# A change to a kernel

A Trainium2 kernel in Tile. Each change is traced through the code before it is run; then its result is given, and at the end why.

## The inputs

From the reference program:

~~~python
D_MODEL = 4096
BATCH = 1
SEQ = 256
DEPTH = 1
N_MIXERS = 2
N_HEADS = 32
HEAD_DIM = D_MODEL // N_HEADS
ATT_WIDTH = N_HEADS * HEAD_DIM
CONV_WIDTH = D_MODEL
CONV_GROUPS = 32
CONV_K = 3
Q_BLOCK = 128
RMS_EPS = 1e-6
kernel_name = "hybrid_stickbreak_shortconv_trunk"
_drawn_inputs = setup_inputs
def setup_inputs(seed: int = 0) -> dict:
    key = jax.random.key(seed)
    ks = jax.random.split(key, 10)
    f32 = jnp.float32
    nrm = lambda k, shape, fan_in: jax.random.normal(k, shape, f32) * (fan_in ** -0.5)
    gain = lambda k: 1.0 + 0.02 * jax.random.normal(k, (D_MODEL,), f32)
    return {
        "x": jax.random.normal(ks[0], (BATCH, SEQ, D_MODEL), f32),
        "norm_attn": gain(ks[1]),
        "w_in_attn": nrm(ks[2], (D_MODEL, 4 * ATT_WIDTH), D_MODEL),
        "w_out_attn": nrm(ks[3], (ATT_WIDTH, D_MODEL), ATT_WIDTH),
        "norm_conv": gain(ks[4]),
        "w_in_conv": nrm(ks[5], (D_MODEL, 4 * CONV_WIDTH), D_MODEL),
        "conv_w": nrm(ks[6], (CONV_K, CONV_WIDTH), CONV_K),
        "w_out_conv": nrm(ks[7], (CONV_WIDTH, D_MODEL), CONV_WIDTH),
        "final_norm": gain(ks[8]),
    }
def setup_inputs(seed=0):
    import zlib
    import numpy as np
    out = dict(_drawn_inputs(seed))
    spreads = {}
    factors = {'norm_attn': 4.925, 'final_norm': 2.829}
    for name, (base, spread) in spreads.items():
        noise = np.random.default_rng([zlib.crc32(name.encode()), seed]).standard_normal(out[name].shape)
        drawn = base * np.exp(spread * noise) if base else spread * noise
        out[name] = __import__('jax').numpy.asarray(drawn.astype(out[name].dtype))
    for name, factor in factors.items():
        out[name] = (out[name] * factor).astype(out[name].dtype)
    return out
~~~

## The kernel

This version passes the check below. Parts that the changes do not touch are left out, as marked.

~~~python
import heapq
import math
from contextlib import ExitStack
import concourse.bass as bass
import concourse.tile as tile
from concourse import mybir
from concourse._compat import with_exitstack
from concourse.masks import make_identity
F32 = mybir.dt.float32
F32R = mybir.dt.float32r
BF16 = mybir.dt.bfloat16
AF = mybir.ActivationFunctionType
ALU = mybir.AluOpType
AX = mybir.AxisListType
PSUM = bass.MemoryType.PSUM
DRAM = bass.MemoryType.DRAM
P = 128
S = 256
D = 4096
H = 32
NT = S // P
KC = D // P
CW = 256
HG = CW // P
NB = D // CW
W = 2 * CW
NJ = D // W
KT = 2
NS = KC // KT
EPS = 1e-6
RUNS = {"e": (4, 8), "c": (4, 4), "g": (2, 8)}
BEHIND_OTHERS = ("ccc", "ecc", "eee", "eee", "eee", "eee", "cce")
IN_STEP = ("cce", "ecc")
BEHIND = {("turn", 0): ("eee", "eee")}
WARM, IDLE = 10, 640
SEVEN = (1, 2, 3, 5, 6, 7, 9, 10, 11, 13, 14)
SEVEN_OUT = (1, 2, 5, 7, 9, 10, 11, 13, 14)
TABLE = 1400
SOONER = 1.5
LATE, LATE_ADD = 1600, 2200
RAW_BUFS = 7
HIGHS = 7
LOWS = 5
ROWS = 3
SINGLES = 2
LAST_STEPS = (0, 1, 3, 2, 4, 6, 5, 13, 7, 8, 9, 14, 10, 11, 12, 15)
EIGHT_LAST = (11, 13, 14)
KEPT = 5
LAST_ORDER = (5, 4, 2, 3)
SPREAD = (10, 1.0)
HEADS_AHEAD = 0
SUMS_LATER = 2
H_LATER = 3
GAIN_LATER = 30.0
ON_SCALAR = ((1, 3, 5), (1, 3))
AHEAD, SUMS_AHEAD = 6.0, 3.0
BLOCKS_LATER = 2
FORMS_BEHIND = 3
PLAIN = {"C11": 1, "C21": 6, "C12": 7, "C22": 3}
PLAIN_FORMS = ("A11", "A21", "A12", "A22")
EIGHT_FORMS = PLAIN_FORMS + ("D1", "D2")
SEVEN_FORMS = ("A11", "S3", "A12", "A22", "S1", "S4", "S2")
PLACES = {f: k for forms in (SEVEN_FORMS, EIGHT_FORMS) for k, f in enumerate(forms)}
BOTH, SECOND = slice(0, 2), slice(1, 2)
SEVEN_PARTS = (
    (0, BOTH, ((1, "A11", 0), (2, "A12", 1))),
    (1, SECOND, ((3, "S4", 0),)),
    (1, BOTH, ((7, "S3", 0), (5, "S1", 1))),
    (0, BOTH, ((6, "S2", 0), (4, "A22", 1))),
)
EIGHT_PARTS = (
    (0, BOTH, ((2, "A11", 0), (2, "A12", 1), (4, "A21", 0), (4, "A22", 1))),
    (1, BOTH, ((5, "A21", 0), (5, "A22", 1), (3, "D1", 0), (3, "D2", 1))),
)
def plain_part(k, one, two):
    return k, BOTH, ((one, "A11", 0), (two, "A21", 0), (one, "A12", 1), (two, "A22", 1))
def vector_ns(n):
    return 67 + 1.0417 * n
def scalar_ns(n):
    return 98 + n / 1.2
def tensor_ns(n):
    return 0.4167 * n + 8.5 if n > 128 else 109.0
class Plan:
    TAIL = {"tensor": 190, "vector": 114, "scalar": 125, "gpsimd": 50, "sync": 50}
    LEAD = 195
    class Engine:
        def __init__(self, tc, engine):
            self.tc, self.engine = tc, engine
        def __getattr__(self, name):
            def call(*args, **kw):
                return self.tc.keep_in_program_order(getattr(self.engine, name)(*args, **kw))
            return call
    def __init__(self, tc):
        self.now, self.serial, self.events = 0.0, 0, []
        self.free = dict.fromkeys(self.TAIL, 0.0)
        self.waiting = {e: [] for e in self.TAIL}
        self.told, self.asleep = {}, {}
        self.rings, self.moved = {}, 0.0
        self.here = 0.0
        for name in self.TAIL:
            setattr(self, name, self.Engine(tc, getattr(tc.nc, name)))
    def later(self, when, f, *args):
        self.serial += 1
        heapq.heappush(self.events, (when, self.serial, f, args))
    def run(self, until=math.inf):
        while self.events and self.events[0][0] <= until:
            self.now, _, f, args = heapq.heappop(self.events)
            f(*args)
        if self.events:
            return
        assert not self.asleep, list(self.asleep)
        assert not any(r[2] for r in self.rings.values()), [n for n, r in self.rings.items() if r[2]]
    def start(self, work):
        self.later(self.now, self.step, work)
    def step(self, work):
        request = next(work, None)
        if request is not None:
            request(lambda: self.step(work))
    def tell(self, name):
        assert name not in self.told, name
        self.told[name] = self.now
        for f in self.asleep.pop(name, ()):
            f()
    def until(self, *names, lead=0):
        def request(go):
            missing = [n for n in names if n not in self.told]
            if missing:
                self.asleep.setdefault(missing[0], []).append(lambda: request(go))
            else:
                self.later(max([self.now] + [self.told[n] + lead for n in names]), go)
        return request
    def ring(self, name, places):
        self.rings[name] = [places, 0, []]
    def take(self, *names, sooner=False):
        def request(go, k=0):
            if k == len(names):
                self.later(self.now, go)
                return
            ring = self.rings[names[k]]
            if ring[1] < ring[0]:
                ring[1] += 1
                request(go, k + 1)
            else:
                ring[2].insert(0 if sooner else len(ring[2]), lambda: request(go, k + 1))
        return request
    def give(self, *names):
        for name in names:
            ring = self.rings[name]
            assert ring[1], name
            if ring[2]:
                ring[2].pop(0)()
            else:
                ring[1] -= 1
    def work(self, engine, cost, emit, key=None, after=None, hold=True, moves=(), wait=0):
        def request(go):
            if wait:
                self.later(self.now + wait, ready, go)
            else:
                ready(go)
        def ready(go):
            self.serial += 1
            item = (self.here if key is None else key, self.serial, cost, emit, after, go, hold, moves)
            heapq.heappush(self.waiting[engine], item)
            self.later(max(self.now, self.free[engine]), self.turn, engine)
        return request
    def turn(self, engine):
        if self.free[engine] > self.now or not self.waiting[engine]:
            return
        _, _, cost, emit, after, go, hold, moves = heapq.heappop(self.waiting[engine])
# ... lines 170 to 173 left out
        for k, (size, adds) in enumerate(moves):
# ... lines 175 to 192 left out
):
    nc = Plan(tc)
    scale = 1.0 / math.sqrt(P)
    cp = ctx.enter_context(tc.tile_pool(name="const", bufs=1))
    wp = ctx.enter_context(tc.tile_pool(name="weights", bufs=1))
    sp = ctx.enter_context(tc.tile_pool(name="stationary", bufs=1))
    dp = ctx.enter_context(tc.tile_pool(name="spill", bufs=1, space=DRAM))
    acc = ctx.enter_context(tc.tile_pool(name="acc", bufs=1, space=PSUM))
    att = ctx.enter_context(tc.tile_pool(name="att", bufs=1, space=PSUM))
    rooms = ExitStack()
    ap = rooms.enter_context(tc.tile_pool(name="attention", bufs=1))
    ep = None
    tc.nc.scalar.preload_act_table_set("natural_log_exp_and_others")
    def minus(out_, full, part):
        nc.vector.tensor_tensor(out=out_, in0=full, in1=part.bitcast(F32), op=ALU.subtract)
    units = []
# ... lines 209 to 215 left out
    LAST = len(units) - 1
# ... lines 217 to 235 left out
    starts, ends, first, left, place_of = {}, {}, {}, {}, {}
    PRODUCT = 3 * tensor_ns(W)
# ... lines 238 to 247 left out
    def place_at(u, s):
        return place_of[u + int(s // NS), step_at(u + int(s // NS), int(s % NS))]
    def soon(c=4.0):
        return nc.here + 1e3 * c
    def dve(emit, n, key=None, more=0, **kw):
        n = n if isinstance(n, tuple) else (n,)
        cost = sum(vector_ns(m) for m in n) + 122 * (len(n) - 1) + more
        return nc.work("vector", cost, emit, soon() if key is None else key, **kw)
    def act(emit, n, key=None, **kw):
        n = n if isinstance(n, tuple) else (n,)
        cost = sum(scalar_ns(m) for m in n) + 100 * (len(n) - 1)
        return nc.work("scalar", cost, emit, soon() if key is None else key, **kw)
    FULL_P, FULL_S = (P,) * 2, (W,) * 2
    since_others, words = 0, BEHIND_OTHERS
    def ten(emit, *n, what):
        def others():
            nonlocal since_others, words
            first_ = BEHIND.get(what, ())
            since_others, words = 0, first_ + BEHIND_OTHERS[len(first_) :]
            emit()
        return nc.work("tensor", 40 + sum(tensor_ns(m) for m in n), others, nc.here - 1e4, wait=400)
    def moved(engine, emit, sizes, key, after=None, hold=False, adds=False, wait=0):
        issue = 550 if engine == "gpsimd" else 330
        return nc.work(
            engine, issue * len(sizes), emit, key, after=after, hold=hold, moves=[(4 * P * n, adds) for n in sizes],
            wait=wait,
        )
    def together(*works):
        for w in works:
            nc.start(w)
    for name, places in (
        ("raw", RAW_BUFS), ("w", HIGHS), ("wl", LOWS), ("s", SINGLES), ("gh", ROWS), ("one", 1), ("two", 1),
        ("att", 1), ("heads", 1),
        *((f"b{b}", 1) for b in range(1, 8)),
# ... lines 282 to 284 left out
    raws = wp.tile([P, RAW_BUFS, HG, KT, CW], F32, name="raw")
    raw_free, raw_at = list(range(RAW_BUFS)), {}
    lows_left, tile_left = {}, {}
    quad_parts = {}
    for n, p in enumerate(parts):
        quad_parts.setdefault(p["quad"], []).append(n)
        tile_left[p["tile"]] = tile_left.get(p["tile"], 0) + 1
    def load():
        seven = [parts[quad_parts[q][0]]["seven"] for q in range(len(quads))]
        tiles = [(2 * q - 1.5 if t and seven[q] else 2 * q + t, q, t) for q in range(len(quads)) for t in range(2)]
        for _, q, t in sorted(tiles):
# ... lines 296 to 303 left out
            def both():
                for i, c in enumerate(blocks):
                    nc.sync.dma_start(r[:, i], w[c, s])
            yield moved(
                "sync", both, [KT * CW] * HG, first[quad_parts[q][0]] + t, after=lambda q=q, t=t: nc.tell(("raw", q, t))
            )
    def add_block(q):
        yield nc.until(("raw", q, 1))
        w, blocks, s = quads[q][1]
        r = raw[q, 1]
        def both():
            for i, c in enumerate(blocks):
                nc.gpsimd.dma_start(r[:, i, 0, :], w[c, s][:, 1, :], accum_op=ALU.add)
        yield moved("gpsimd", both, [CW] * HG, first[quad_parts[q][0]] - 2e4, after=lambda: nc.tell(("T3", q)), adds=True)
    def tile_done(*tile):
        tile_left[tile] -= 1
        if not tile_left[tile]:
            raw_free.append(raw_at[tile])
            nc.give("raw")
    def low_done(n):
        lows_left[n] -= 1
        if not lows_left[n]:
            nc.tell(("lows", n))
            tile_done(*parts[n]["tile"])
    def sums(q):
        a, b, c, d = quad_parts[q]
        one, two = raw[q, 0], raw[q, 1]
        for k in range(2):
            tile_left[q, k] += 1
        def add(to, at_, f, g, key, op=ALU.add):
            return dve(
                lambda: nc.vector.tensor_tensor(out=to[:, :, at_, :], in0=f, in1=g, op=op), W,
                key - SUMS_AHEAD * 1e3, more=120 if op == ALU.subtract else 10,
            )
        yield nc.until(("lows", a), ("T3", q))
        yield add(one, 0, one[:, :, 0, :], two[:, :, 0, :], first[c], ALU.subtract)
        yield nc.until(("lows", b))
        at = [raw_at[q, k] for k in range(2)]
        both = raws[:, min(at) : max(at) + 1 : abs(at[0] - at[1]), :, 1, :]
        more = raws[:, at[0] : at[0] + 1, :, 0, :].broadcast_to([P, 2, HG, CW])
        yield dve(
            lambda: nc.vector.tensor_tensor(out=both, in0=more, in1=both, op=ALU.add), 2 * W,
            first[c] - SUMS_AHEAD * 1e3, more=10,
        )
        nc.tell(("sums", c))
        nc.tell(("sums", d))
        for k in range(2):
            tile_done(q, k)
    def halves(t):
        return t.rearrange("p (c i n) -> p c i n", c=KT, i=HG)
    def piece(n, c, there):
        p = parts[n]
        yield nc.until(*there)
        full = raw[p["tile"]][:, :, p["place"], :][:, :, c, :].rearrange("p i c n -> p c i n")
        h = wh[n][:, c]
        size = (c.stop - c.start) * W
        key = first[n] - (AHEAD * 1e3 if p["seven"] and p["i"] < 2 else 0)
        yield act(lambda: nc.scalar.copy(h, full), size, key - 2.0 * 1e3)
        if p["size"] == KT:
            if c.start == 0:
                yield nc.take("wl")
                wl[n] = halves(wp.tile([P, KT * W], F32R, tag="wl", name=f"wl{n}", bufs=LOWS))
                nc.tell(("lowslot", n))
            else:
                yield nc.until(("lowslot", n))
        l = wl[n][:, c]
        if n == 0:
            yield nc.until(("sh", c.start))
        yield dve(lambda: minus(l, full, h), size, key, more=10)
        for k in range(c.start, c.stop):
            nc.tell(("low", n, k))
        low_done(n)
    def split(size, tag, bufs):
        for n, p in enumerate(parts):
            if p["size"] != size:
                continue
            q = p["quad"]
            t = p["tile"][1]
            if size == KT:
                yield nc.take(tag)
            yield nc.until(("raw", q, t))
            if size < KT:
                yield nc.take(tag)
            wh[n] = halves(wp.tile([P, KT * W], F32R, tag="wh" if size == KT else "s", name=f"wh{n}", bufs=bufs))
            if size == 1:
                wh[n], wl[n] = wh[n][:, 0:1], wh[n][:, 1:2]
            cuts = [slice(k, k + 1) for k in range(KT)] if n == 0 else [slice(0, size)]
            lows_left[n] = len(cuts)
            if p["seven"] and p["i"] == 0:
                nc.start(sums(q))
            for c in cuts:
                nc.start(piece(n, c, [("sums", n)] if p["seven"] and p["i"] > 1 else [("raw", q, t)]))
    gcol = cp.tile([P, KC], F32, name="gcol")
    scalars = cp.tile([P, 24], F32, name="scalars")
    scalars_used = 0
    def scalar_of_rows(n=1):
        nonlocal scalars_used
        scalars_used += n
        return scalars[:, scalars_used - n : scalars_used]
    forms = {}
    def new_forms(i, what):
        n = len(SEVEN_FORMS if i in (SEVEN if what == "s" else SEVEN_OUT) else EIGHT_FORMS)
        h = sp.tile([P, n, P], F32R, tag=f"xh{i}", name=f"{what}h{i}")
        l = sp.tile([P, n, P], F32R, tag=f"xl{i}", name=f"{what}l{i}")
        forms[i] = h, l
        return h, l
    def both_parts(i, to, f, key):
        h, l = (t[:, to, :] for t in forms[i])
        n = (to.stop - to.start) * P
        yield act(lambda: nc.scalar.copy(h, f), n, key - 1e3)
        yield dve(lambda: minus(l, f, h), n, key)
    def differences(i, y, key):
        y4 = y.rearrange("p (a b) c -> p a b c", a=KT)
        yield dve(
            lambda: nc.vector.tensor_tensor(
                out=y4[:, :, 0, :], in0=y4[:, :, 0, :], in1=y4[:, :, 1, :], op=ALU.subtract
            ),
            2 * P, key,
        )
        yield from both_parts(i, slice(4, 6), y4[:, :, 0, :], key)
    def sums_of(i, y, what, key):
        tt = nc.vector.tensor_tensor
        if i not in (SEVEN if what == "n" else SEVEN_OUT):
            yield from differences(i, y, key)
        else:
            def four():
                tt(out=y[:, 0, :], in0=y[:, 1, :], in1=y[:, 0, :], op=ALU.subtract)
                tt(out=y[:, 1, :], in0=y[:, 3, :], in1=y[:, 1, :], op=ALU.subtract)
                tt(out=y[:, 3, :], in0=y[:, 0, :], in1=y[:, 3, :], op=ALU.subtract)
                tt(out=y[:, 2, :], in0=y[:, 2, :], in1=y[:, 3, :], op=ALU.add)
            yield dve(four, (P, P, P, P), key)
            yield from both_parts(i, slice(4, 7), y[:, 1:4, :], key)
            yield nc.until(("used", 0 if what == "n" else OUT0, i))
            yield from both_parts(i, slice(1, 2), y[:, 0:1, :], key)
        nc.tell(("form", what, i))
    def blocks_of(i):
        key = place_of[0, i]
        tag = ("one", "two", "s", "s")[i % 4]
        yield nc.take(tag)
        pool, inside, bufs = (wp, "s", SINGLES) if tag == "s" else (ap, tag, 1)
        y = pool.tile([P, KT, S], F32, tag=inside, name=f"xs{i}", bufs=bufs)
# ... lines 445 to 447 left out
        if i:
# ... lines 449 to 451 left out
            def scaled():
                for c in range(KT):
                    nc.scalar.activation(y[:, c, :], y[:, c, :], AF.Copy, scale=gain(c))
                nc.scalar.copy(h[:, 0:4, :], y4)
            yield act(scaled, (S, S, 2 * S), key - 2e3)
            yield dve(lambda: minus(l[:, 0:4, :], y4, h[:, 0:4, :]), 2 * S, key)
        else:
            yield moved("scalar", lambda: nc.scalar.dma_start(gcol, gain_in), [KC], key - 1)
            yield moved("scalar", lambda: nc.scalar.dma_start(y, xT[i]), [KT * S], key - 1, hold=True)
            for c in range(KT):
                hc, lc = (t[:, 2 * c : 2 * c + 2, :].rearrange("p a b -> p (a b)") for t in (h, l))
                yield dve(
                    lambda: nc.vector.tensor_scalar(out=hc, in0=y[:, c, :], scalar1=gain(c), scalar2=None, op0=ALU.mult),
                    S, key - 1,
                )
                nc.tell(("sh", c))
                yield nc.until(("low", 0, c))
                yield dve(
                    lambda: nc.vector.scalar_tensor_tensor(
                        out=lc, in0=y[:, c, :], scalar=gain(c), in1=hc.bitcast(F32), op0=ALU.mult, op1=ALU.subtract
# ... lines 472 to 477 left out
            def scaled():
                for c in range(KT):
                    nc.scalar.activation(y[:, c, :], y[:, c, :], AF.Copy, scale=gain(c))
# ... lines 481 to 483 left out
    def blocks_all():
        for i in range(1, NS):
            if i > 3:
                yield nc.until(("used", 0, i - 4))
            nc.start(blocks_of(i))
    together(blocks_of(0), load(), blocks_all())
    nc.run(1e3)
    warm = att.tile([P, W], F32, tag="att", name="warm")
    for k in range(WARM):
        idle = wp.tile([P, IDLE], BF16, tag="gh", name=f"idle{k}", bufs=ROWS)
        nc.vector.memset(idle, 0.0)
        nc.tensor.matmul(warm, idle[:, 0:P], idle[:, 0:W], start=True, stop=True)
    ident = ap.tile([P, P], F32, name="ident")
    make_identity(tc.nc, ident)
    nc.rings["gh"][1] += 1
    squares_f = wp.tile([P, 2, P], F32, tag="gh", name="squares_f", bufs=ROWS)
# ... lines 500 to 509 left out
    off = ap.tile([P, 1, P], BF16, name="off")
    ident_b = ap.tile([P, P], BF16, name="ident_b")
    neg_tri = ap.tile([P, P], F32R, name="neg_tri")
    neg_one = neg_tri[:, 0:1].broadcast_to([P, P])
    def newton(r, v, name):
        e = scalar_of_rows()
        nc.vector.scalar_tensor_tensor(out=e, in0=r, scalar=r, in1=v, op0=ALU.mult, op1=ALU.mult)
        nc.vector.tensor_scalar(out=e, in0=e, scalar1=-0.5, scalar2=1.5, op0=ALU.mult, op1=ALU.add)
        return e
    NQ = NJ
    squares_of_rows = cp.tile([P, NT, NJ + 1], F32, name="squares_of_rows")
    ssq_x = squares_of_rows[:, :, 0:NQ]
    rs = {}
    def x_stats():
        for i in range(NT * NQ):
            t, q = divmod(i, NQ)
            w = D // NQ
            yield nc.until(("used", 0, 1 + i * 11 // 16))
            yield nc.take("gh")
            nc.start(x_stat(i, t, q, w))
    def x_stat(i, t, q, w):
        xr = wp.tile([P, w], F32, tag="gh", name=f"xr{i}", bufs=ROWS)
        yield moved(
            "sync", lambda: nc.sync.dma_start(xr, x[t * P : (t + 1) * P, q * w : (q + 1) * w]), [w], soon(), hold=True
        )
        yield nc.take("att")
        junk = att.tile([P, w], F32, tag="att", name=f"junk{i}")
        yield act(
            lambda: nc.scalar.activation(junk, xr, AF.Square, accum_out=ssq_x[:, t, q : q + 1]), w
        )
        nc.give("att", "gh")
        nc.tell(("stat", i))
    def x_factor():
        yield nc.until(*(("stat", i) for i in range(NT * NQ)))
        tot = scalar_of_rows(NT)
        def total():
            nc.vector.reduce_sum(tot, ssq_x, axis=AX.X)
            nc.vector.tensor_scalar(out=tot, in0=tot, scalar1=1.0 / D, scalar2=EPS, op0=ALU.mult, op1=ALU.add)
        yield dve(total, (128, 128))
        r = scalar_of_rows(NT)
        def root():
            nc.scalar.activation(r, tot, AF.Ln)
            nc.scalar.activation(r, r, AF.Exp, scale=-0.5)
        yield act(root, (128, 128))
        rs["v"] = scalar_of_rows(NT)
        def factor():
            for t in range(NT):
                c = slice(t, t + 1)
                e = newton(r[:, c], tot[:, c], f"rin{t}")
                nc.vector.tensor_tensor(out=rs["v"][:, c], in0=r[:, c], in1=e, op=ALU.mult)
        yield dve(factor, (128,) * 6)
        nc.tell("factor")
    def constants():
        yield nc.until(("used", 0, 1))
        yield dve(lambda: nc.vector.tensor_copy(neg_tri, tri_f), P)
        yield dve(lambda: nc.vector.tensor_copy(off, off_f), P)
        yield dve(lambda: nc.vector.tensor_copy(ident_b, ident), P)
        nc.give("gh")
    def combine(u, one, two, what):
        bank = ev[u]
        key = place_of[u + 1, 0] - SOONER * 1e3
        row = [rs["v"][:, t : t + 1] if u < OUT0 else 1.0 for t in range(NT)]
        def add(to, b, f, n):
            return dve(lambda: nc.vector.tensor_tensor(out=to, in0=bank[b], in1=f, op=ALU.add), W, key + n)
        def add_scaled(to, b, f, n, t):
            if u >= OUT0:
                return add(to, b, f, n)
            return dve(
                lambda: nc.vector.scalar_tensor_tensor(
                    out=to, in0=bank[b], scalar=row[t], in1=f, op0=ALU.mult, op1=ALU.add
                ),
                W, key + n, more=60,
            )
        def scaled(to, f, t):
            return act(lambda: nc.scalar.activation(to, f, AF.Copy, scale=row[t]), W, key - 2e3)
        yield act(lambda: nc.scalar.copy(two[:, 0, :], bank[1]), W, key - 2e3)
        yield scaled(one[:, 0, :], bank[1], 0)
        nc.give("b1")
        def early():
            yield nc.until(("full", u, 6))
            yield add(two[:, 0, :], 6, two[:, 0, :], 0)
            nc.give("b6")
            yield nc.until(("full", u, 7))
            yield add(two[:, 1, :], 7, two[:, 0, :], 0)
            nc.give("b7")
            yield scaled(one[:, 1, :], two[:, 1, :], 1)
            nc.tell(("early", u))
            for t in (1, 0):
                if u < OUT0:
                    yield scaled(two[:, t, :], two[:, t, :], t)
                nc.tell(("early", u, t))
        def first_():
            yield nc.until(("full", u, 2))
            yield add_scaled(one[:, 0, :], 2, one[:, 0, :], 1, 0)
            nc.give("b2")
            yield nc.until(("full", u, 4), ("early", u))
            yield add_scaled(one[:, 1, :], 4, one[:, 1, :], 2, 1)
            nc.give("b4")
            nc.tell((what[0], u))
        def second():
            yield nc.until(("full", u, 5))
            for t in (1, 0):
                yield nc.until(("early", u, t))
                yield add_scaled(two[:, t, :], 5, two[:, t, :], 3, t)
            nc.give("b5")
            yield nc.until(("full", u, 3))
            yield add_scaled(two[:, 0, :], 3, two[:, 0, :], 4, 0)
            nc.give("b3")
            nc.tell((what[1], u))
        together(early(), first_(), second())
    def out_of(u):
        if u < 1:
            yield nc.until(("full", u, PLAIN["C11"]), "factor")
        else:
            yield nc.until(("full", u, 1))
        yield nc.take("one", "two")
        one = st["qk", u] = ap.tile([P, NT, W], F32, tag="one", name=f"qk_sb{u}")
        two = st["gv", u] = ap.tile([P, NT, W], F32, tag="two", name=f"gv_sb{u}")
        if u >= 1:
            yield from combine(u, one, two, ("qk", "gv"))
            return
        key = place_of[u + 1, 0] - 2e3
        for dst, col, t in ((one, 1, 0), (one, 1, 1), (two, 2, 0), (two, 2, 1)):
            b = PLAIN[f"C{t + 1}{col}"]
            yield nc.until(("full", u, b))
            yield act(
                lambda: nc.scalar.activation(dst[:, t, :], ev[u][b], AF.Copy, scale=rs["v"][:, t : t + 1]), W, key
            )
            nc.give(f"b{b}")
# ... lines 639 to 641 left out
    def gate(u):
        yield nc.until(("gv", u))
        g = st["gv", u][:, :, 0:CW]
        n = NT * CW
        yield act(lambda: nc.scalar.activation(g, g, AF.Silu), n + TABLE)
        nc.tell(("gate", u))
    def mm3(out_, a, b, start, stop, orders):
        (ah, al), (bh, bl) = a, b
        for k, (x, y) in enumerate(((ah, bh), (ah, bl), (al, bh))):
            q, e = RUNS[orders[k]]
            to, y = (t.rearrange("p (h q e) -> p q h e", q=q, e=e) for t in (out_, y))
            nc.tensor.matmul(to, x, y, start=start and k == 0, stop=stop and k == 2, skip_group_check=True)
    BW = 3 * P
    not_before = off.broadcast_to([P, 2, P])
    def head(u, i):
        yield nc.take("att", "gh", sooner=True)
        tr = att.tile([P, 2, S], F32, tag="att", name=f"tr{u}_{i}")
        def turn():
            for k in range(2):
                for t in range(NT):
                    c = k * CW + i * P
                    nc.tensor.transpose(tr[:, k, t * P : (t + 1) * P], st["qk", u][:, t, c : c + P], ident)
        yield ten(turn, P, P, P, P, what=("turn", i))
        if i == HG - 1:
            nc.give("one")
        qk = wp.tile([P, 2, S], F32, tag="gh", name=f"qkT{u}_{i}", bufs=ROWS)
        yield act(lambda: nc.scalar.copy(qk, tr), 2 * S)
        nc.give("att")
        yield nc.take("att", sooner=True)
        bank = att.tile([P, W], F32, tag="att", name=f"z{u}_{i}")
        z, gT = bank[:, 0:BW], bank[:, BW:W]
        def turned(to, t):
            nc.tensor.transpose(to, st["gv", u][:, t, i * P : (i + 1) * P], ident)
        def scores():
            kw = dict(stop=False, skip_group_check=True)
            nc.tensor.matmul(z[:, 0:P], qk[:, 1, P:S], qk[:, 0, P:S], start=True, **kw)
            nc.tensor.matmul(z[:, P:BW], qk[:, 1, 0:P], qk[:, 0, :], start=False, **kw)
            diagonal = z[:, 0 : 2 * P].rearrange("p (a b) -> p a b", a=2)
            nc.tensor.matmul(diagonal, ident_b, not_before, start=False, **kw)
        yield ten(scores, *FULL_P, *FULL_S, 2 * P, what=("scores", i))
        nc.give("gh")
        yield nc.take("gh", sooner=True)
        f = wp.tile([P, BW], F32, tag="gh", name=f"f{u}_{i}", bufs=ROWS)
        def soft():
            nc.scalar.activation(f, z, AF.Abs, scale=scale)
            nc.scalar.activation(f, f, AF.Exp, scale=-1.0)
            nc.scalar.activation(f, f, AF.Ln, bias=1.0)
            nc.scalar.activation(f, f, AF.Copy, scale=1.0 / scale)
        yield act(soft, (BW, BW, BW, BW + (0 if i else TABLE)))
        yield dve(
            lambda: nc.vector.scalar_tensor_tensor(out=f, in0=z, scalar=0.0, in1=f, op0=ALU.max, op1=ALU.add), BW
        )
        yield nc.take("gh", "gh", sooner=True)
        fh, fl = (wp.tile([P, BW], F32R, tag="gh", name=f"f{k}{u}_{i}", bufs=ROWS) for k in "hl")
        yield act(lambda: nc.scalar.copy(fh, f), BW)
        yield dve(lambda: minus(fl, f, fh), BW)
        nc.give("gh")
        if i == 0:
            yield nc.until(("gate", u))
        def scan():
            kw = dict(start=False, skip_group_check=True)
            nc.tensor.matmul(z, neg_tri, fh, stop=False, **kw)
            nc.tensor.matmul(z, neg_tri, fl, stop=False, **kw)
            nc.tensor.matmul(z[:, 2 * P : BW], neg_one, fh[:, 0:P], stop=False, **kw)
            nc.tensor.matmul(z[:, 2 * P : BW], neg_one, fl[:, 0:P], stop=True, **kw)
            turned(gT, 0)
        yield ten(scan, BW, BW, P, P, P, what=("scan", i))
        nc.give("gh", "gh")
        gated = st["gv", u][:, :, i * P : (i + 1) * P]
        yield nc.take("gh", sooner=True)
        a = wp.tile([P, BW], F32, tag="gh", name=f"a{u}_{i}", bufs=ROWS)
        def weights_of():
            nc.scalar.activation(a, z, AF.Relu, scale=-scale)
            nc.scalar.activation(a, a, AF.Exp, scale=-1.0)
        yield act(weights_of, (BW, BW))
        yield act(lambda: nc.scalar.copy(gated[:, 0, :], gT), P)
        nc.give("att")
        yield nc.take("att", sooner=True)
        bank2 = att.tile([P, BW], F32, tag="att", name=f"o{u}_{i}")
        o, gT2 = bank2[:, 0:S], bank2[:, S:BW]
        v = lambda t: st["gv", u][:, t, CW + i * P : CW + (i + 1) * P]
        def out_of_head():
            kw = dict(skip_group_check=True)
            nc.tensor.matmul(o, v(0), a[:, P:BW], start=True, stop=False, **kw)
            nc.tensor.matmul(o[:, P:S], v(1), a[:, 0:P], start=False, stop=True, **kw)
            turned(gT2, 1)
        yield ten(out_of_head, *FULL_P, *FULL_S, P, what=("values", i))
        nc.give("gh")
        yield act(lambda: nc.scalar.copy(gated[:, 1, :], gT2), P)
        o2 = o.rearrange("p (t b) -> p t b", t=NT)
        yield dve(lambda: nc.vector.tensor_tensor(out=gated, in0=o2, in1=gated, op=ALU.mult), S)
        nc.give("att")
    spill = {}
    def heads(u):
# ... lines 736 to 740 left out
        spill[u] = dp.tile([P, 4, P], F32, name=f"spill{u}")
        there = spill[u].rearrange("p (i t) b -> p t i b", t=NT)
        here = st["gv", u][:, :, 0:CW].rearrange("p t (i b) -> p t i b", i=HG)
        def out_():
            for t in range(NT):
                nc.gpsimd.dma_start(there[:, t], here[:, t])
        yield moved("gpsimd", out_, [2 * P] * NT, soon(), after=lambda: (nc.give("two"), nc.tell(("spilled", u))))
    def heads_of(s, key, which=slice(0, 4)):
        yield nc.take("gh")
        y = wp.tile([P, 4, P], F32, tag="gh", name=f"p{s}", bufs=ROWS)
        n = (which.stop - which.start) * P
        yield moved("gpsimd", lambda: nc.gpsimd.dma_start(y[:, which, :], spill[s][:, which, :]), [n], key, hold=True)
        return y
    def later_than(u, s):
        s = int(SPREAD[0] + SPREAD[1] * s)
        return "used", u + s // NS, s % NS
    def blocks_of_heads(s):
        key = place_at(OUT0, max(s - HEADS_AHEAD, 0))
        if s < NS - 1:
            yield nc.until(("used", NB - 1, s), later_than(NB - 1, s), ("spilled", s))
# ... lines 761 to 765 left out
        nc.tell(("form", "o", s))
        key = min(place_at(OUT0, s + SUMS_LATER), place_of[OUT0 + 1, s] - 3e3)
        if s in SEVEN_OUT and s < NS - 1:
            nc.give("gh")
            yield nc.until(("used", OUT0, s))
# ... lines 771 to 773 left out
    def again(s):
        yield nc.until(("used", LAST - 1, s))
        key = place_of[LAST, s] - 12 * PRODUCT
        y = yield from heads_of(s, key)
        yield from both_parts(s, slice(1, 2), y[:, 1:2, :], key)
        yield from differences(s, y, key)
        nc.give("gh")
        nc.tell(("form", "r", s))
# ... lines 782 to 784 left out
    def make_room():
        nonlocal ep
        rooms.close()
        ep = ctx.enter_context(tc.tile_pool(name="last", bufs=1))
    def new_h(c):
        if 2 <= c < NJ - 4:
            pair = wp.tile([P, KT, W], F32, tag="wh", name=f"h{c}", bufs=HIGHS)
# ... lines 792 to 799 left out
        for t in range(NT):
# ... lines 801 to 805 left out
            hs[c, t] = pool.tile([P, W], F32, tag=tag, name=f"h{c}_{t}", bufs=bufs)
    class Rows:
        def __init__(self, c):
            self.c = c
        def __getitem__(self, at_):
            return hs[self.c, at_[1]]
    def load_out(c, t):
        pool, tag, bufs = (sp, "x" + "hl"[t] + str(LAST_STEPS[c - NJ + 4]), 1) if c >= NJ - 2 else (wp, "gh", ROWS)
        xres[c, t] = pool.tile([P, W], F32, tag=tag, name=f"xres{c}_{t}", bufs=bufs)
        return moved(
            "sync", lambda: nc.sync.dma_start(xres[c, t], x[t * P : (t + 1) * P, c * W : (c + 1) * W]), [W], soon(),
            after=lambda: nc.tell(("xres", c, t)),
        )
    def load_gain(c):
        grow[c] = wp.tile([P, W], F32, tag="gh", name=f"grow{c}", bufs=ROWS)
        return moved(
            "sync", lambda: nc.sync.dma_start(grow[c], gain_out[:, c * W : (c + 1) * W].partition_broadcast(P)), [W],
            soon(), after=lambda: nc.tell(("grow", c)),
        )
    def squares(c, t, place, cut, key=None):
        junk = att.tile([P, cut.stop - cut.start], F32, tag="att", name=f"sq{c}_{t}_{cut.start}")
        yield act(
            lambda: nc.scalar.activation(
                junk, hs[c, t][:, cut], AF.Square, accum_out=ssq_h[:, t, place : place + 1]
            ),
            (cut.stop - cut.start, 64), key and key - 1e3,
        )
    ALL = slice(0, W)
    def gain_on(c, t, key=None):
        h = hs[c, t]
        yield nc.until(("grow", c))
        yield dve(lambda: nc.vector.tensor_tensor(out=h, in0=h, in1=grow[c], op=ALU.mult), W, key)
    def block_out(c, t, key):
        h = hs[c, t]
        yield nc.take("gh")
        yield load_out(c, t)
        yield nc.until(("xres", c, t))
        yield nc.take("att")
        yield dve(lambda: nc.vector.tensor_tensor(out=h, in0=h, in1=xres[c, t], op=ALU.add), W, key)
        nc.give("gh")
        yield from squares(c, t, c, ALL, key)
        nc.give("att")
        yield from gain_on(c, t, key + GAIN_LATER * 1e3)
    def blocks_out(u, c):
        for d in range(2):
            for t in range(NT):
                yield nc.until(("used", u, step_at(u, 2 * (NT * d + t))), ("C", u - 1))
                if t == 0:
                    yield nc.take("gh")
                    yield load_gain(c + d)
                key = place_at(u, 2 * (NT * d + t) + H_LATER)
                yield from block_out(c + d, t, key)
            nc.give("gh")
            nc.tell(("h", c + d))
    def plain_h(u, c):
        yield nc.until(*(("spilled", v) for v in range(NB)), ("full", u, PLAIN["C11"]))
        make_room()
        for k in range(2):
            new_h(c + k)
        for k in range(2):
            for t in range(NT):
                b = PLAIN[f"C{t + 1}{k + 1}"]
                yield nc.until(("full", u, b))
                yield act(lambda: nc.scalar.copy(hs[c + k, t], ev[u][b]), W, place_of[u + 1, 0] - 2e3)
                nc.give(f"b{b}")
        nc.tell(("C", u))
    def mixed_h(u, c):
        yield nc.until(("full", u, 1))
        if c == 2:
            yield nc.take("w", "w")
        if c == NJ - 4:
            yield nc.take("raw", "gh")
        for k in range(2):
            new_h(c + k)
        yield from combine(u, Rows(c), Rows(c + 1), ("C1", "C2"))
        yield nc.until(("C1", u), ("C2", u))
        nc.tell(("C", u))
    def last_h():
        u, c = LAST, NJ - 2
        bank = ev.setdefault(u, {})
        key = place_of[u + 1, 0] - (KEPT * 4 + 8) * PRODUCT
        late = place_of[u + 1, 0]
        add = lambda to, f, g, k=late, n=W: dve(
            lambda: nc.vector.tensor_tensor(out=to, in0=f, in1=g, op=ALU.add), n, k
        )
        for d in range(2):
            yield nc.until(("used", u, LAST_STEPS[d]))
            new_h(c + d)
        for d in range(2):
            yield nc.until(("used", u, LAST_STEPS[2 + d]))
            for t in range(NT):
                yield load_out(c + d, t)
        yield nc.until(("h", c - 1))
        for d in range(2):
            yield nc.take("gh")
            yield load_gain(c + d)
        one, two = ([hs[c + d, t] for t in range(NT)] for d in range(2))
        yield nc.until(("full", u, 1))
        yield act(lambda: nc.scalar.copy(two[0], bank[1]), W, key)
        yield act(lambda: nc.scalar.copy(one[0], bank[1]), W, key)
        yield nc.until(("full", u, 6))
        yield add(two[0], bank[6], two[0], key)
        yield nc.until(("full", u, 7))
        yield add(two[1], bank[7], two[0], key)
        yield act(lambda: nc.scalar.copy(one[1], two[1]), W, key)
        for t, b, d in ((1, 5, 1), (1, 4, 0), (0, 2, 0), (0, 3, 1)):
            nc.start(block_done(c + d, t, b, bank, add, key + 10 * (NT - 1 - t), late))
        yield nc.until("C22")
        yield add(two[0], bank[5], two[0], late - 1)
        nc.tell("C12")
    def block_done(c, t, b, bank, add, key, late):
        h, last = hs[c, t], b in (4, 3)
        yield nc.until(("xres", c, t))
        yield add(h, h, xres[c, t], key)
        yield nc.until(("full", LAST, b), *(["C12"] if b == 3 else ()))
        cuts = (slice(0, CW), slice(CW, W)) if last else (ALL,)
        for k, cut in enumerate(cuts):
            yield add(h[:, cut], bank[b][:, cut], h[:, cut], late - 2, cut.stop - cut.start)
            nc.start(part_done(c, t, NJ - 2 + last + k, cut, late))
        if b == 5:
            nc.tell("C22")
    def part_done(c, t, place, cut, late):
        yield nc.take("att")
        yield from squares(c, t, place, cut, late)
        nc.give("att")
        if place == NJ - 2:
            yield dve(lambda: mean_before_last(t), (NJ * NT, 64), late)
            nc.tell(("mean", t))
        elif place == NJ - 1:
            yield nc.until(("mean", t))
            yield dve(lambda: joined(t), 64, late - 2)
            nc.tell(("most", t))
        else:
            yield nc.until(("most", t))
            yield from finish(c, t, late)
    def mean_before_last(t):
        m = mean_h[:, t : t + 1]
        nc.vector.reduce_sum(m, ssq_h[:, t, 0 : NJ - 1], axis=AX.X)
        nc.vector.tensor_scalar(out=m, in0=m, scalar1=1.0 / D, scalar2=EPS, op0=ALU.mult, op1=ALU.add)
    most = {}
    def joined(t):
        most[t] = scalar_of_rows()
        nc.vector.scalar_tensor_tensor(
            out=most[t], in0=ssq_h[:, t, NJ - 1 : NJ], scalar=1.0 / D, in1=mean_h[:, t : t + 1], op0=ALU.mult, op1=ALU.add
        )
    def finish(last, t, late):
        v, r, f = (scalar_of_rows() for _ in range(3))
        second = ssq_h[:, t, NJ : NJ + 1]
        def root():
            nc.scalar.activation(r, second, AF.Ln, scale=1.0 / D, bias=most[t])
            nc.scalar.activation(r, r, AF.Exp, scale=-0.5)
        yield act(root, (1, 1), late - 2)
        def factor():
            nc.vector.scalar_tensor_tensor(
                out=v, in0=second, scalar=1.0 / D, in1=most[t], op0=ALU.mult, op1=ALU.add
            )
            e = newton(r, v, f"rout{t}")
            nc.vector.tensor_tensor(out=f, in0=r, in1=e, op=ALU.mult)
        yield dve(factor, (1, 1, 1, 1), late - 2)
        nc.tell(("factor", t))
        for k, c in enumerate(range(NJ)):
            nc.start(rows_out(c, t, f, late + 100 * (NT - t) + k))
    def rows_out(c, t, f, key):
        h = hs[c, t]
        if c >= NJ - 2:
            yield nc.until(("grow", c), *([("factor", 0)] if t and c == NJ - 1 else ()))
            yield dve(
                lambda: nc.vector.scalar_tensor_tensor(
                    out=h, in0=h, scalar=f, in1=grow[c], op0=ALU.mult, op1=ALU.mult
                ),
                W, key + (1e4 if t and c == NJ - 1 else 0),
            )
        elif c in ON_SCALAR[t]:
            yield act(lambda: nc.scalar.activation(h, h, AF.Copy, scale=f), W, key)
        else:
            yield dve(
                lambda: nc.vector.tensor_scalar(out=h, in0=h, scalar1=f, scalar2=None, op0=ALU.mult), W // 2, key
            )
        yield moved("sync", lambda: nc.sync.dma_start(out[t * P : (t + 1) * P, c * W : (c + 1) * W], h), [W], key)
    def count_down(*name):
        left[name] -= 1
        return not left[name]
    def done(n, k):
        p = parts[n]
        u, s = p["u"], p["s"]
        if ends[u, p["prods"][k][0]] == (n, k):
            nc.tell(("full", u, p["prods"][k][0]))
        if count_down("part", n):
            nc.give(*(("w", "wl") if p["size"] == KT else ("s",)))
        if count_down("step", u, s):
            nc.tell(("used", u, s))
    def product(n, k):
# ... lines 998 to 1000 left out
        h, l = forms[p["s"]]
        orders = "eee"
        if since_others < len(words):
            orders = words[since_others]
# ... lines 1005 to 1007 left out
        mm3(
            ev[p["u"]][b],
            (h[:, PLACES[f], :], l[:, PLACES[f], :]),
            tuple(t[:, c].rearrange("p i n -> p (i n)") for t in (wh[n], wl[n])),
            starts[p["u"], b] == (n, k),
            ends[p["u"], b] == (n, k),
            orders,
        )
    def products():
        for g, (n, k) in enumerate(order):
# ... lines 1018 to 1020 left out
            if u < 1:
                what = "s"
            elif u < OUT0:
                what = "n"
            elif u == OUT0:
                what = "o"
            else:
                what = "r" if u == LAST and s in EIGHT_LAST else "p"
            if starts[u, b] == (n, k):
                yield nc.take(f"b{b}")
                ev.setdefault(u, {})[b] = acc.tile([P, W], F32, tag=f"b{b}", name=f"acc{u}_{b}")
            yield nc.until(("low", n, c), ("form", what, s), lead=nc.LEAD)
            yield nc.work(
                "tensor", PRODUCT, lambda: product(n, k), g * PRODUCT, after=lambda n=n, k=k: done(n, k), hold=False
# ... lines 1035 to 1037 left out
    def in_turn(works):
        for w in works:
            yield from w
# ... lines 1041 to 1044 left out
    U = OUT0
# ... lines 1046 to 1054 left out
def kernel(**inputs):
# ... lines 1056 to 1061 left out
    def tiles(w):
        n = w.shape[1] // CW
        return w.reshape(NS, KT, P, n, CW).transpose(3, 0, 2, 1, 4)
# ... lines 1065 to 1075 left out
    for name, v in given.items():
        v = _np.ascontiguousarray(v)
        arrays[f"in_{name}_dram"] = v
        args.append(
            nc.dram_tensor(f"in_{name}_dram", v.shape, _mybir.dt.from_np(v.dtype), kind="ExternalInput").ap()
        )
    args.append(nc.dram_tensor("out_0_dram", (S, D), F32, kind="ExternalOutput").ap())
# ... lines 1083 to 1087 left out
~~~

## The check

Each version is built for the chip and then run in the instruction-level simulator with its race detector on. The run must end, and the outputs must be finite and agree with the reference within bounds. A version can fail by a data race, a semaphore race, a deadlock, NaN or inf, wrong values, a read of memory that it has not written, or a refusal by the build. The simulator fills memory that was never written with NaN and refuses most reads of bytes that still belong to an earlier tile. Tile gives a tile its slot at its first write; tiles of one tag take their slots in the order in which the code first writes them, while other ready work may be reordered; a deadlock over slots is found when the kernel is built.

## Change 1, to the kernel above

~~~diff
--- before.py
+++ after.py
@@ -33,8 +33,8 @@
 IN_STEP = ("cce", "ecc")
 BEHIND = {("turn", 0): ("eee", "eee")}
 WARM, IDLE = 10, 640
-SEVEN = (1, 2, 3, 5, 6, 7, 9, 10, 11, 13, 14)
-SEVEN_OUT = (1, 2, 5, 7, 9, 10, 11, 13, 14)
+SEVEN = (0, 1, 2, 4, 5, 7, 8, 10, 11, 13, 14)
+SEVEN_OUT = (1, 2, 5, 7, 8, 10, 11, 13, 14)
 TABLE = 1400
 SOONER = 1.5
 LATE, LATE_ADD = 1600, 2200
@@ -53,7 +53,7 @@
 H_LATER = 3
 GAIN_LATER = 30.0
 ON_SCALAR = ((1, 3, 5), (1, 3))
-AHEAD, SUMS_AHEAD = 6.0, 3.0
+AHEAD, SUMS_AHEAD = 6.0, 5.0
 BLOCKS_LATER = 2
 FORMS_BEHIND = 3
 PLAIN = {"C11": 1, "C21": 6, "C12": 7, "C22": 3}
@@ -404,7 +404,7 @@
     def new_forms(i, what):
         n = len(SEVEN_FORMS if i in (SEVEN if what == "s" else SEVEN_OUT) else EIGHT_FORMS)
         h = sp.tile([P, n, P], F32R, tag=f"xh{i}", name=f"{what}h{i}")
-        l = sp.tile([P, n, P], F32R, tag=f"xl{i}", name=f"{what}l{i}")
+        l = sp.tile([P, 7, P], F32R, tag=f"xl{i%2 if 6<i<13 else i}", name=f"{what}l{i}")
         forms[i] = h, l
         return h, l
     def both_parts(i, to, f, key):
@@ -683,14 +683,9 @@
         yield nc.take("gh", sooner=True)
         f = wp.tile([P, BW], F32, tag="gh", name=f"f{u}_{i}", bufs=ROWS)
         def soft():
-            nc.scalar.activation(f, z, AF.Abs, scale=scale)
-            nc.scalar.activation(f, f, AF.Exp, scale=-1.0)
-            nc.scalar.activation(f, f, AF.Ln, bias=1.0)
+            nc.scalar.activation(f, z, AF.Softplus, scale=scale)
             nc.scalar.activation(f, f, AF.Copy, scale=1.0 / scale)
-        yield act(soft, (BW, BW, BW, BW + (0 if i else TABLE)))
-        yield dve(
-            lambda: nc.vector.scalar_tensor_tensor(out=f, in0=z, scalar=0.0, in1=f, op0=ALU.max, op1=ALU.add), BW
-        )
+        yield act(soft, (BW + TABLE, BW))
         yield nc.take("gh", "gh", sooner=True)
         fh, fl = (wp.tile([P, BW], F32R, tag="gh", name=f"f{k}{u}_{i}", bufs=ROWS) for k in "hl")
         yield act(lambda: nc.scalar.copy(fh, f), BW)
@@ -713,7 +708,7 @@
         def weights_of():
             nc.scalar.activation(a, z, AF.Relu, scale=-scale)
             nc.scalar.activation(a, a, AF.Exp, scale=-1.0)
-        yield act(weights_of, (BW, BW))
+        yield act(weights_of, (BW, BW + TABLE))
         yield act(lambda: nc.scalar.copy(gated[:, 0, :], gT), P)
         nc.give("att")
         yield nc.take("att", sooner=True)
~~~

### Trace

1. The diff, hunk by hunk.
 - Constants: `SEVEN` becomes (0, 1, 2, 4, 5, 7, 8, 10, 11, 13, 14) and `SEVEN_OUT` becomes (1, 2, 5, 7, 8, 10, 11, 13, 14). They set the shape of the `xh`/`xl` tiles, the branch in `sums_of`, and which parts are "seven".
 - `SUMS_AHEAD` goes from 3.0 to 5.0. It is a priority key in `sums`.
 - `new_forms`: `l` is always [P, 7, P], and its tag is `f"xl{i%2 if 6<i<13 else i}"` in pool `sp` (bufs=1).
 - `soft`: Abs, Exp and Ln on the scalar engine and a vector max/add are replaced by one `AF.Softplus`. Tile `f` (tag gh) and PSUM `z` are touched.
 - `weights_of`: the cost gains `TABLE`. Its instructions are unchanged.

2. Constants. Old `SEVEN` has 11 entries and new `SEVEN` has 11. The steps outside it were 0, 4, 8, 12, 15 and are now 3, 6, 9, 12, 15. The new `SEVEN_OUT` (9 entries) is a subset of the new `SEVEN`, so the "o" tiles never enlarge a tag beyond the "s" tiles.
 High forms in bytes: 11 × 7 × 512 + 5 × 6 × 512 = 39424 + 15360 = 54784, before and after. There is no growth.

3. Does step 0 as a seven-form step upset the first unit? `blocks_of(0)` writes `t[:, 2 * c : 2 * c + 2, :]` for c = 0 and 1, which are places 0 to 3. `PLACES` puts A11, A21, A12, A22 at 0 to 3, since the later `EIGHT_FORMS` loop overrides A12 and A22 to 2 and 3. S3 takes place 1, S1 takes 4, S4 takes 5 and S2 takes 6.
 `sums_of` fills 4:7, and overwrites place 1 only after `nc.until(("used", 0, i))`. With 7 places for i = 0 every index is in range. The tail of `blocks_of` is partly left out, so the handling of `y` there cannot be checked. No fault shows in the printed lines.

4. `SUMS_AHEAD`: the data waits in `sums` remain, namely `nc.until(("lows", a), ("T3", q))` and `nc.until(("lows", b))`. The key only reorders ready vector work. Tile derives the dependences from the accesses, so the value alone cannot produce a race.

5. `new_forms`, tags by hand.
 - i = 0: xl0. i = 1: xl1. i = 2 to 6: xl2 to xl6.
 - i = 7: 7 % 2 = 1, so xl1. i = 8: xl0. i = 9: xl1. i = 10: xl0. i = 11: xl1. i = 12: xl0.
 - i = 13, 14, 15: own tags.
 So xl0 serves steps 0, 8, 10, 12 and xl1 serves steps 1, 7, 9, 11. The pool is `tc.tile_pool(name="stationary", bufs=1)`, so each tag has one slot. Space shrinks to ten tags of 3584 bytes.
 Question: is the low tile of step 0 dead before that of step 8 is first written?

6. Lifetime of the step 0 low tile. `product` takes `h, l = forms[p["s"]]` and passes `l[:, PLACES[f], :]` to `mm3`, whose third matmul reads it as `al`. The index is the step alone, not the unit.
 In unit 0 the awaited form is "s". For 1 <= u < OUT0 it is `what = "n"`, which is told by `sums_of(i, y, "n", ...)`. That generator obtains its destination through `both_parts`, with `h, l = (t[:, to, :] for t in forms[i])`, so it adds sums to the same tiles and makes no new ones. The x forms are thus kept over all units before OUT0. The low tile of step 0 is read in unit 0, then in unit 1 and onward. A fresh tile for the attention output is needed only at "o", and that waits on `("used", NB - 1, s)`, also printed for s < NS - 1.
 Could `forms[0]` be replaced between units 0 and 1? The keys of `forms` are the plain step i, and `new_forms(8, ...)` stores at key 8. Nothing printed replaces key 0 there.

7. Running it. The call to `new_forms` inside `blocks_of` is in a left-out line, but `blocks_of` uses `h` and `l` per step, with `minus(l[:, 0:4, :], y4, h[:, 0:4, :])` as a write of the low tile.
 - First trips: `blocks_of(0)` writes the low tile of 0 in slot xl0, and that of step 1 goes in xl1.
 - Middle trip: `blocks_all` starts `blocks_of(7)` after `("used", 0, 3)`. Its `minus` writes a tile of tag xl1, while the step 1 tile is still to be read in unit 1. `blocks_of(8)` starts after `("used", 0, 4)` and wants xl0, still owned by step 0.
 - Last trips: steps 11 and 12 repeat this.
 `Plan` has no ring for the xl tags; a `take` on them does not exist in the printed code. Its own model therefore lets the emission continue and cannot object.

8. What Tile makes of the emission. A tile is released when all its accessors are done, and the next tile of the tag gets the slot at its first write. The first write of the step 7 low tile must wait for the release of the step 1 low tile, whose accessors include unit 1's products of step 1.
 Unit 0's products of step 7 need the step 7 low tile through `yield nc.until(("low", n, c), ("form", what, s), ...)` and through the matmul's read. The wrapper `Engine` sends each call through `tc.keep_in_program_order`, so unit 1's step 1 matmuls stand behind unit 0's step 7 matmuls on the tensor queue. The cycle is: write of low 7, release of low 1, unit 1 step 1 matmul, unit 0 step 7 matmul, write of low 7.

9. Could another ordering escape it? Unit 1's products write `acc.tile([P, W], F32, tag=f"b{b}")`, in a pool with bufs=1. `SEVEN_PARTS` has `(1, "A11", 0)`, so step 1 of unit 1 writes b1. Bank b1 of unit 0 holds `PLAIN["C11"]`, and its copy out waits for `("full", u, b)`, which needs the accumulation over all 16 steps of unit 0, step 7 included. The data alone closes the loop. `order` is partly left out, but step 1 of unit 1 cannot finish before unit 0 finishes its b1 sum. The xl0 pair 0 and 8 forms the same cycle.
 Stale low data, the other imaginable outcome, would require Tile to hand over the slot with readers pending; its release rule prevents that.

10. `soft`. The old result was max(z, 0) + ln(1 + exp(-|scale·z|))/scale. The new one is softplus(scale·z)/scale, which is the same function. Input is PSUM fp32 and output is SBUF fp32, both legal for the scalar engine. The removed vector step was the only other reader of `z` there, and `f` is written before `fh` and `fl` read it.
 The Trainium skill's page on ScalarE activation LUTs says functions load as named sets and that the compiler back end places a load before an activation that needs one. It does not say which set holds Softplus, so its availability stays open. This question does not depend on the slots.

11. `weights_of`: only the cost changes, and Relu then Exp still write `a` in order. This closes.

12. Weighing. The shared low tags make a certain cycle over slots on every schedule: steps 7 to 12 in unit 0 wait for tiles that unit 1 still reads. It is met when the kernel is built. Softplus support is a lesser, open doubt, and a refusal there would be the alternative. The forecast is a deadlock over slots xl0 and xl1, found at build time.

Verdict before the run: it deadlocks (chance of passing: 3 in 100).

### Result

The version deadlocked.

~~~text
DeadlockException: Deadlock detected!
Tile sl7_407 (needed by I-510, InstTensorTensor from kernel.py::91) is waiting for a slot of tag 'xl1' of pool 'stationary' (bufs=1); all of that tag's slots are held by sl1_87.
Tile xs9_550 (needed by I-553, InstDMACopy from kernel.py::91) is waiting for a slot of tag 'two' of pool 'attention' (bufs=1); all of that tag's slots are held by xs5_311.
If the tiles on a line above must be live at the same time, raise bufs= for their tag or give some of them another tag.
  line 1078, in kernel: with _tile.TileContext(nc) as tc:
~~~

## Trying a fix

Step 8 found it: `sl7_407` waits for `xl1`, held by `sl1_87`, because the folded tag puts steps 1 and 7 in one slot. The second line, `xs9_550` behind `xs5_311`, likely follows. Each step needs its own low slot, with `n` places for the old total.

~~~diff
--- before.py
+++ after.py
@@ -405,5 +405,5 @@
         n = len(SEVEN_FORMS if i in (SEVEN if what == "s" else SEVEN_OUT) else EIGHT_FORMS)
         h = sp.tile([P, n, P], F32R, tag=f"xh{i}", name=f"{what}h{i}")
-        l = sp.tile([P, 7, P], F32R, tag=f"xl{i%2 if 6<i<13 else i}", name=f"{what}l{i}")
+        l = sp.tile([P, n, P], F32R, tag=f"xl{i}", name=f"{what}l{i}")
         forms[i] = h, l
         return h, l
~~~

Steps 7 to 12 no longer wait for low tiles that unit 1 reads. Eleven tags of 3584 bytes and five of 3072 make 54784 bytes, the total of the version that passed; seven places everywhere would have added 2560. The new step sets and priority key remain. The open risk is `AF.Softplus`: the build reached slot allocation with it, but its table set and its values in the simulator have not been exercised. Chance of passing: 66 in 100.

The patched version passed the check.

The run confirms that one low slot per step removes the deadlock, and that `AF.Softplus`, the new step sets and `SUMS_AHEAD` pass together; no run tested these alone, and the patched version was not run on a chip. The patch cures the fault. It gives up the folded tags, with ten tags of 3584 bytes against a restored 54784, so 18944 bytes saved in each partition are lost. No other printed place needs mending.

## Why change 1 failed

The deciding rule is Tile's: a slot passes on only after every accessor of its tile, and pool `stationary` has bufs=1. A later tile of a tag therefore can never be first written where the earlier one, which holds the only slot, has a reader that program order kept on its engine, as `tc.keep_in_program_order` keeps it here, puts behind the later tile's own readers. Before the change `tag=f"xl{i}"` gave each step its own slot, so no low tile of the x forms waited for another step's.

On a chip. The build stops while the instructions are being ordered, so no program exists and nothing reaches a chip.

The trace in hindsight. The forecast was right, and by the real cause. Steps 5 to 8 decided it.

Step 3 is false where it says the later loop "overrides A12 and A22 to 2 and 3": `SEVEN_FORMS` already gives those places, so nothing changes. Step 1 is false where it says the constants set the shape of the `xl` tiles: in the changed line `l` is always [P, 7, P], so they set only that of `xh`.

Step 9 rested partly on left-out lines for unit 0's parts, and step 7 on a left-out call of `new_forms`. The `xl0` pair 0 and 8 is not named by the message and was not run on its own.

The doubt about `AF.Softplus` in step 10 is settled for the check: the patched version keeps that line and passed.

To carry over. When a tag is made to be shared by more tiles than it has slots, find the last access to the earlier tile, over the whole kernel, and ask whether it must come after the first write of the later tile that needs its slot, through any chain of data, slots and program order on an engine.
